# A change to a kernel

A Trainium2 kernel in raw Bass for eight cores. Each change is traced through the code before it is run; then its result is given, and at the end why.

## The inputs

From the reference program:

~~~python
D_MODEL = 1024
BATCH = 32
SEQ = 256
DEPTH = 4
DEC_BATCH = 4
DEC_SEQ = 1024
PAST_LEN = 256
GRID_W = 64
N_HEADS = 16
HEAD_DIM = D_MODEL // N_HEADS
WIN_ROWS_MAX = 8
WIN_COLS = 16
Q_COL_BLOCK = WIN_COLS
K_COL_BLOCK = 2 * WIN_COLS
CONV_WIDTH = 31
D_FF = 4 * D_MODEL
N_MIXERS = 2
N_ATTN = (DEPTH + 1) // 2
N_CONV = DEPTH // 2
RMS_EPS = 1e-6
LN_EPS = 1e-5
kernel_name = "hybrid_natten_conformer_flow_step"
def setup_inputs(seed: int = 0) -> dict:
    key = jax.random.key(seed)
    ks = jax.random.split(key, 21)
    d = D_MODEL
    def nrm(k, shape, s):
        return jax.random.normal(k, shape, jnp.float32) * s
    return {
        "x_prompt": nrm(ks[0], (BATCH, SEQ, d), 1.0),
        "x_sample": nrm(ks[1], (DEC_BATCH, DEC_SEQ, d), 1.0),
        "cache_k": nrm(ks[2], (DEC_BATCH, N_ATTN, PAST_LEN, N_HEADS, HEAD_DIM), 1.0),
        "cache_v": nrm(ks[3], (DEC_BATCH, N_ATTN, PAST_LEN, N_HEADS, HEAD_DIM), 1.0),
        "c": nrm(ks[4], (DEC_BATCH, d), 1.0),
        "c_ctx": nrm(ks[5], (d,), 1.0),
        "norm_g": 1.0 + nrm(ks[6], (DEPTH, 2, d), 0.02),
        "w_ada": nrm(ks[7], (DEPTH, d, 6 * d), 0.5 * d ** -0.5),
        "b_ada": nrm(ks[8], (DEPTH, 6 * d), 0.01),
        "w_qkv": nrm(ks[9], (N_ATTN, d, 3 * d), d ** -0.5),
        "w_o": nrm(ks[10], (N_ATTN, d, d), d ** -0.5),
        "rpb": nrm(ks[11], (N_ATTN, N_HEADS, 2 * WIN_ROWS_MAX - 1, 2 * WIN_COLS - 1), 0.1),
        "w_pw1": nrm(ks[12], (N_CONV, d, 2 * d), d ** -0.5),
        "w_dw": nrm(ks[13], (N_CONV, CONV_WIDTH, d), CONV_WIDTH ** -0.5),
        "b_dw": nrm(ks[14], (N_CONV, d), 0.01),
        "conv_ln_g": 1.0 + nrm(ks[15], (N_CONV, d), 0.02),
        "conv_ln_b": nrm(ks[16], (N_CONV, d), 0.01),
        "w_pw2": nrm(ks[17], (N_CONV, d, d), d ** -0.5),
        "w_up": nrm(ks[18], (DEPTH, d, D_FF), d ** -0.5),
        "w_down": nrm(ks[19], (DEPTH, D_FF, d), D_FF ** -0.5),
        "final_g": 1.0 + nrm(ks[20], (d,), 0.02),
    }
~~~

## The kernel

This version passes the check below. Parts that the changes do not touch are left out, as marked.

~~~python
import contextlib
import numpy as np
import concourse.bass as bass
import concourse.mybir as mybir
from concourse.bass_utils import run_bass_kernel_spmd
F32 = mybir.dt.float32
F32R = mybir.dt.float32r
BF16 = mybir.dt.bfloat16
U8 = mybir.dt.uint8
AF = mybir.ActivationFunctionType
ALU = mybir.AluOpType
D = 1024
TOK = 1536
NT = 3
DEPTH = 4
NEG = -30000.0
SEGP = 286
def piece_plan():
    plan = []
    for l in range(DEPTH):
        for j in range(12):
            plan.append(("ada", l, j))
# ... lines 23 to 40 left out
NPIECE = len(piece_plan())
PLAN = []
def tile_kf(w, f0, nf):
    return np.ascontiguousarray(
        w[:, f0:f0 + nf].reshape(8, 128, nf).transpose(1, 0, 2)).reshape(128, 8 * nf)
def build_wall(inp):
    wall = np.empty((NPIECE, 128, 4096), np.float32)
    for n, (kind, l, j) in enumerate(PLAN):
# ... lines 49 to 73 left out
VOFF = {}
# ... lines 75 to 80 left out
NV = _nv
def fm(v):
    return np.ascontiguousarray(np.asarray(v, np.float32).reshape(8, 128).T)
def row_start(r):
    return int(np.clip(r - 4, 0, 8))
def chunk_rows(c):
    out = []
    for rq in range(16):
        rs = row_start(rq)
        if rs <= 2 * c + 1 and rs + 7 >= 2 * c:
            out.append(rq)
    return out
# ... lines 93 to 135 left out
def build_ctab(inp):
    t = np.zeros((2, 128, 1152), np.float32)
    for i in range(2):
        w = np.asarray(inp["w_dw"][i], np.float32)
        tv = t[i].reshape(4, 32, 32, 9, 4)
        for fi in range(4):
            for d in range(9):
                for fo in range(4):
                    k = 4 * (d - 4) + fi - fo + 15
                    if 0 <= k < 31:
                        tv[fi, :, :, d, fo] = w[k].reshape(32, 32).T
    return t
def build_cst():
    m = np.zeros((128, 32), np.float32)
    p = np.arange(128)
    m[p, p % 32] = 1.0
    return m
NG, NTAU, PW, NWT = 32, 384, 432, 8
SMB, SQB = 6, 7
LNB = {0: (4, 5), 1: (SMB, SQB), 2: (4, 5)}
class Plan:
    def __init__(self):
        self.todo = {"pe": [], "act": [], "dve": [], "pool": [], "sp": []}
        self.count = {}
        self.at = {}
        self.freed = [None] * 8
        self.held = set()
        self.next_bank = 0
        self.n = {}
        self.loads = 0
        self.pieces = 0
        self.place = {}
        self.late = []
        self.later = []
        self.unfinished = []
    def add(self, engine, signal, kind, key, *more, by=1):
        self.todo[engine].append((kind, key) + more)
        self.count[signal] = self.count.get(signal, 0) + by
        self.at[(kind,) + key] = (signal, self.count[signal])
        return self.at[(kind,) + key]
    def turn(self, name):
        k = self.n.get(name, 0)
        self.n[name] = k + 1
        return k
    def bank(self, lo=0, hi=8):
        for _ in range(9):
            i = self.next_bank
            if i < lo or i >= hi:
                i = lo
            self.next_bank = i + 1
            if i not in self.held:
                return i, self.freed[i]
        assert False
    def load_piece(self, place, emptied=None):
        n = self.loads
        if n < NPIECE:
            self.loads += 1
            self.place[n] = place
            self.add("pool", f"ring{place}", "load", (n,), place, emptied, by=16)
    def take_piece(self, kind, l, j):
        n = self.pieces
        self.pieces += 1
        PLAN.append((kind, l, j))
        return n
    def drop_piece(self, n):
        self.load_piece(self.place[n], ("products", self.count["products"]))
    def tick(self, rate=1):
        for it in self.late:
            it[0] -= 1
        while self.late and self.late[0][0] <= 0:
            self.late.pop(0)[1]()
        for _ in range(rate):
            if self.later:
                self.later.pop(0)[1]()
    def flush(self):
        while self.late:
            self.late.pop(0)[1]()
        while self.later:
            self.later.pop(0)[1]()
    def want_normed(self, t):
        while any(it[1] == t for it in self.unfinished):
            if any(it[0] == t for it in self.later):
                self.later.pop(0)[1]()
            else:
                self.late.pop(0)[1]()
def slot_of(t):
    return 0 if t < 2 else 1
# ... lines 223 to 236 left out
def make_plan():
    p = Plan()
    at = p.at
# ... lines 240 to 248 left out
    def ada_piece(lo=0, hi=8):
        if not ada:
            return
        l, j = ada.pop(0)
        b, freed = p.bank(lo, hi)
        n = p.take_piece("ada", l, j)
        p.add("pe", "products", "ada", (l, j), n, b, freed)
        p.drop_piece(n)
        p.freed[b] = p.add("dve", "mods", "mods", (l, j), b)
        if j in (3, 9):
            p.add("dve", "mods", "coef", (l, j // 6))
    def norm_begin(l, k, banks=(5, 6, 7)):
        p.flush()
        nid = (l, k)
        for t in range(NT):
            p.unfinished.append((nid, t))
        p.held.update(banks)
        return {"nid": nid, "banks": banks, "cnt": [0] * NT}
    def norm_chunk(ctx, c, t, source, lag=3, over=None):
        l, k = ctx["nid"]
        s = p.turn("sq")
        p.add("act", "squares", "sq", (l, k, c, t), s, source, over)
        p.n["sq_slot", s] = ("nsum", l, k, c, t)
        p.late.append([lag, lambda: norm_sum(ctx, c, t, s)])
    def norm_sum(ctx, c, t, s):
        l, k = ctx["nid"]
        b = ctx["banks"][t]
        n = ctx["cnt"][t]
        ctx["cnt"][t] += 1
        p.add("pe", "products", "nsum", (l, k, c, t), s, b, n, p.freed[b] if n == 0 else None)
        if n == 7:
            m = p.turn("rstd")
            p.add("act", "rstd", "nln", (l, k, t), b, m)
            p.add("act", "rstd", "rstd", (l, k, t), b, m)
            p.n["rstd_slot", m] = ("rstd", l, k, t)
            for cc in range(8):
                p.later.append((t, lambda cc=cc: norm_out(ctx, cc, t)))
    def norm_out(ctx, c, t):
# ... lines 287 to 289 left out
        done = p.add("dve", "norm_mul", "nmul", (l, k, c, t), b, m)
# ... lines 291 to 296 left out
            p.add("act", "normed", "normed", (l, k, c, t), m, None)
        if c == 7:
            p.freed[b] = done
            p.held.discard(b)
            p.unfinished.remove((ctx["nid"], t))
    def dense(what, l, j, fc, t, n, ready):
        b, freed = p.bank()
        p.add("pe", "products", "dense", (what, l, j, fc, t), n, b, freed, ready)
        return b
    def residual(what, l, j, fc, t, fch, g0, b, ctx, lag):
        prod = ("oprod", l, fch, t) if what == "o" else ("dense", what, l, j, fc, t)
        p.freed[b] = p.add("dve", "resid", "resid", (what, l, j // 4 if what == "down" else 0, fch, t), prod, b, g0)
        if ctx is not None:
            norm_chunk(ctx, fch, t, p.freed[b], lag)
    def mlp(l, order):
# ... lines 312 to 342 left out
        for t in range(NT):
            for j in (6, 7):
                for fc in range(2):
                    b = dense("down", l, j, fc, t, last[j - 6], at["hid", l, 7, 3, t])
                    residual("down", l, j, fc, t, (j % 4) * 2 + fc, 40, b, ctx, 2)
                    p.tick(8)
        for n in last:
            p.drop_piece(n)
    def attention_tables(l):
        i = l // 2
        ended = ("products", p.count.get("products", 0)) if l else None
        p.add("pool", "ld_tab0", "tab", (i, 0), ended, by=16)
        p.add("pool", "ld_ck", "ck", (i,), by=16)
        p.add("pool", "ld_cv", "cv", (i,), by=16)
        p.add("pool", "ld_tab1", "tab", (i, 1), None, by=16)
    def attention(l, arriving=None):
# ... lines 359 to 367 left out
        def group(kind, key, n, ready, lo, hi, evac):
            state = {}
            def part(k0, k1):
                if k0 == 0:
                    state["b"], state["freed"] = p.bank(lo, hi)
                job = (n, state["b"], state["freed"], ready, k0, k1)
                if k1 < 8:
                    p.todo["pe"].append((kind, key) + job)
                else:
                    p.add("pe", "products", kind, key, *job)
                    evac(state["b"])
            return part
        def proj(m, hp, t, lo=0, hi=8):
            def evac(b):
                prod = ("proj", i, m, hp, t)
                if m == 0:
                    p.freed[b] = p.add("dve", "q_out", "q_out", (i, hp, t), prod, b)
                else:
                    s = p.turn("stage")
                    p.freed[b] = p.add("dve", "staged", "staged", (s,), prod, b)
                    p.add("pool", "kv_cast", "k_out", (i, hp, t), s)
                    p.n["stage_slot", s] = ("k_out", i, hp, t)
                    p.add("sp", f"kv{s % 4}", "kv_store", (s,), (i, hp, t), None, by=16)
            return group("proj", (i, m, hp, t), pieces["qk", hp // 2], ("normed", l, 0), lo, hi, evac)
        def vprod(j, blk, lo=0, hi=8):
            def evac(b):
                s = p.turn("stage")
                p.freed[b] = p.add("dve", "staged", "staged", (s,), ("vprod", i, j, blk), b)
                p.add("pool", "kv_cast", "v_out", (i, j, blk), s)
                p.n["stage_slot", s] = ("v_out", i, j, blk)
                p.add("sp", f"kv{s % 4}", "kv_store", (s,), None, (i, blk, j), by=16)
            return group("vprod", (i, j, blk), pieces["v", j], ("normed", l, 0), lo, hi, evac)
        def oprod(fch, t, lo=0, hi=8, ctx=None):
            def evac(b):
                residual("o", l, fch // 4, fch % 4, t, fch, 16, b, ctx, 2)
                if ctx is None:
                    stored = [at["kv_store", p.n["stage"] - 1 - m] for m in range(4)]
                    p.add("act", "squares", "sq_early", (l, fch), at["resid", "o", l, 0, fch, t], stored)
                    at["sq", l, 1, fch, t] = at["sq_early", l, fch]
            return group("oprod", (l, fch, t), pieces["o", fch // 4], at["att_out", i, 7, 4 * t // 2 + 1], lo, hi, evac)
        def whole(part):
            part(0, 8)
            p.tick(8)
        for t in range(NT):
            p.want_normed(t)
            parts = [proj(0, 0, t), proj(1, 0, t)]
# ... lines 414 to 419 left out
                        norm_chunk(arriving, c, t + 1, at["x", t + 1], 2)
                whole(part)
        p.drop_piece(pieces["v", 0])
        p.held.update(range(6))
        def ada_now():
            if ("ada", 0) in pieces and pieces["adas"]:
                n, la, ja = pieces["adas"].pop(0)
                b, freed = p.bank(6, 8)
                p.add("pe", "products", "ada", (la, ja), n, b, freed)
                p.drop_piece(n)
                p.freed[b] = p.add("dve", "mods", "mods", (la, ja), b)
                if ja in (3, 9):
                    p.add("dve", "mods", "coef", (la, ja // 6))
# ... lines 433 to 445 left out
        def scores(k):
            st = steps[k]
            b = 2 * (k % 2)
            p.add("pe", "products", "scores", (i, k), st, b, (p.freed[b], p.freed[b + 1]))
            if st["kind"] == "own":
                st["z"] = p.turn("z")
                for e in range(len(st["ent"])):
                    p.freed[b] = p.add("dve", "biased", "biased", (i, k, e), st, b, st["z"])
        def probs(k):
            st = steps[k]
            b = 2 * (k % 2)
            if st["kind"] == "own":
                p.add("act", "probs", "probs", (i, k), st, b, st["z"])
                p.n["z_slot", st["z"]] = ("probs", i, k)
            else:
                p.freed[b] = p.add("act", "probs", "probs", (i, k), st, b, None)
            p.freed[b + 1] = p.freed[b]
        def values(k):
            st = steps[k]
            p.add("pe", "products", "pv", (i, k), st, p.freed[st["bank"]] if st["first"] else None)
        def sums(k):
            st = steps[k]
            key = (i, st["hp"], st["blk"])
            if ("recip_at", st["bank"]) in p.n:
                p.n[("recip_before",) + key] = p.n["recip_at", st["bank"]]
            p.n["recip_at", st["bank"]] = ("att_out",) + key
            p.add("act", "recip", "sumln", key, k, st)
            p.add("act", "recip", "recip", (i, st["hp"], st["blk"]), st)
        def finish(k):
            st = steps[k]
            p.freed[st["bank"]] = p.add("dve", "att_out", "att_out", (i, st["hp"], st["blk"]), st)
# ... lines 477 to 547 left out
        for fch in range(8):
            p.late.append([2, lambda fch=fch: norm_sum(ctx, fch, 2, None)])
        for t in (0, 1):
            for fch in range(8):
                oprod(fch, t, 0, 8, ctx)(0, 8)
                p.tick(8)
        for j in range(2):
            p.drop_piece(pieces["o", j])
    def conv(l):
# ... lines 557 to 564 left out
        def build_w():
            g = built[0]
            if g < NG:
                built[0] += 1
                p.add("dve", "conv_w", "conv_w", (i, g), at.get(("conv", i, (g - NWT) // 4, 3)))
        def stats(ch):
            p.add("pe", "products", "cstat", (i, ch), [p.freed[SMB], p.freed[SQB]] if ch == 0 else [])
        def conv_chunk(ch):
            for f in range(4):
                b, freed = p.bank()
                p.add("pe", "products", "conv", (i, ch, f), b, freed)
                if f == 2 and sums:
                    stats(sums.pop(0))
                p.freed[b] = p.add("act", "conv_out", "conv_out", (i, ch, f), b)
                if f == 3:
                    p.add("dve", "conv_cp", "conv_cp", (i, ch))
                    p.add("act", "conv_sq", "conv_sq", (i, ch))
            sums.append(ch)
        for j in range(4):
            n = p.take_piece("pw1", l, j)
            for t in range(NT):
                p.want_normed(t)
                for fc in (0, 2, 1, 3):
# ... lines 588 to 593 left out
                        a = gbank[fc - 2]
                        p.freed[a] = p.add("dve", "glu", "glu", (i, j, fc - 2, t), s, a)
                        p.n["sig_slot", s] = ("glu", i, j, fc - 2, t)
                    p.tick(8)
                    if (j, t) >= (1, 0) and built[0] < 8 * j:
                        build_w()
            p.held.update((SMB, SQB))
            p.drop_piece(n)
            for side in range(2):
                p.add("dve", "halo", "halo", (i, j, side))
# ... lines 604 to 612 left out
        for _ in range(4):
            build_w()
        conv_chunk(6)
        conv_chunk(7)
        stats(sums.pop(0))
        p.add("act", "ln_stat", "lnmean", (i,))
        p.freed[SMB] = at["lnmean", i]
        p.add("act", "ln_stat", "lnmsq", (i,))
        p.freed[SQB] = p.add("dve", "ln_var", "lnvar", (i,))
        p.add("act", "ln_stat", "lnln", (i,))
        p.add("act", "ln_stat", "lnrstd", (i,))
        def ln_bcast(t):
            pm, pq = LNB[t]
            p.add("pe", "products", "lnb", (i, t, 0), pm, p.freed[pm])
            p.add("pe", "products", "lnb", (i, t, 1), pq, p.freed[pq])
            p.freed[pm] = p.add("act", "ln_copy", "ln_copy", (i, t, 0), pm)
            p.freed[pq] = p.add("act", "ln_copy", "ln_copy", (i, t, 1), pq)
        def ln_chunk(t, ch):
            engine = "pool" if ch in (2, 5, 7) else "dve"
            m = p.turn("ln_" + engine)
            p.add(engine, "ln_" + engine, "lnsub", (i, t, ch), m)
            p.add(engine, "ln_" + engine, "lnmul", (i, t, ch), m)
            p.add("act", "ln_out", "ln_out", (i, t, ch), m, engine)
            p.n["ln_slot", engine, m] = ("ln_out", i, t, ch)
        ns = [p.take_piece("pw2", l, j) for j in range(2)]
        ctx = norm_begin(l, 1, banks=(7, 6, 5))
        p.held.difference_update((5, 6))
        out_bank = {}
        def product(t, fch):
            out_bank[t, fch] = dense("pw2", l, fch // 4, fch % 4, t, ns[fch // 4], None)
        def gate(t, *chunks):
            for fch in chunks:
                b = out_bank[t, fch]
                done = ("pw2k", i, 7, fch) if t == 0 and fch < 4 else ("dense", "pw2", l, fch // 4, fch % 4, t)
                p.freed[b] = p.add("dve", "resid", "resid", ("pw2", l, 0, fch, t), done, b, 16)
                norm_chunk(ctx, fch, t, p.freed[b], 99)
        def sum_two():
            for _ in range(2):
                p.late.pop(0)[1]()
        ln_bcast(0)
        for ch in range(3):
            ln_chunk(0, ch)
        ln_bcast(1)
        ln_bcast(2)
        for ch in range(3, 8):
            ln_chunk(0, ch)
        for ch in range(8):
            ln_chunk(1, ch)
# ... lines 661 to 665 left out
        for fch in (4, 5, 6):
            product(0, fch)
        gate(0, 0, 1, 2, 3)
        product(0, 7)
        gate(0, 4, 5, 6, 7)
        for ch in range(8):
            ln_chunk(2, ch)
        for fch in range(7):
            product(1, fch)
            if 1 <= fch <= 4:
                sum_two()
        gate(1, 0)
        product(1, 7)
        gate(1, 1, 2, 3, 4, 5, 6, 7)
        p.want_normed(0)
        p.held.add(6)
        for fch in range(6):
# ... lines 683 to 691 left out
        for c, it in enumerate(p.late):
# ... lines 693 to 722 left out
class Waits:
    def __init__(self, engine, sems):
        self.engine, self.sems, self.seen = engine, sems, {}
    def wait_ge(self, name, value):
        if self.seen.get(name, 0) < value:
            self.seen[name] = value
            self.engine.wait_ge(self.sems[name], value)
def build_program():
    nc = bass.Bass("TRN2", target_bir_lowering=False)
    xT_d = nc.dram_tensor("xT", [D, TOK], F32, kind="ExternalInput").ap()
    wall_d = nc.dram_tensor("wall", [NPIECE, 128, 4096], F32, kind="ExternalInput").ap()
    vec_d = nc.dram_tensor("vecs", [128, NV], F32, kind="ExternalInput").ap()
    tab_d = nc.dram_tensor("tabs", [2, 8, 128, 2944], F32, kind="ExternalInput").ap()
    ckT_d = nc.dram_tensor("ckT", [2, D, 256], F32, kind="ExternalInput").ap()
    cv_d = nc.dram_tensor("cv", [2, 256, D], F32, kind="ExternalInput").ap()
    ct_d = nc.dram_tensor("ctab", [2, 128, 1152], F32, kind="ExternalInput").ap()
    cs_d = nc.dram_tensor("cst", [128, 32], F32, kind="ExternalInput").ap()
    yT_d = nc.dram_tensor("yT", [D, TOK], F32, kind="ExternalOutput").ap()
    kT_d = nc.dram_tensor("kTo", [2, D, TOK], F32, kind="ExternalOutput").ap()
    vo_d = nc.dram_tensor("vo", [2, TOK, D], F32, kind="ExternalOutput").ap()
    xT = nc.alloc_sbuf_tensor("xTs", [128, 8, TOK], F32)
    hT = nc.alloc_sbuf_tensor("hTs", [128, 8, TOK], BF16)
    vecs = nc.alloc_sbuf_tensor("vecs_s", [128, NV], F32)
    mods = [nc.alloc_sbuf_tensor(f"mod{n}", [128, 48, 2], F32) for n in range(2)]
    coefs = [nc.alloc_sbuf_tensor(f"coef{n}", [128, 2, 8, 2], F32) for n in range(2)]
    scond = nc.alloc_sbuf_tensor("scond", [128, 8, 2], BF16)
    cst = nc.alloc_sbuf_tensor("cst_s", [128, 32], BF16)
    wr = nc.alloc_sbuf_tensor("wr", [128, 1152], BF16)
    ones_b = nc.alloc_sbuf_tensor("onesb", [128, 128], BF16)
    sel = nc.alloc_sbuf_tensor("sel", [128, 128], F32)
    ring = [nc.alloc_sbuf_tensor(f"ring{i}", [128, 4096], BF16) for i in range(3)]
    big = nc.alloc_sbuf_tensor("big", [128, 77824], U8)
    scr = nc.alloc_sbuf_tensor("scr", [128, 30208], U8)
    psum = nc.alloc_psum_tensor("ps", [128, 4096], F32)
    ps = [psum[:, 512 * i:512 * i + 512] for i in range(8)]
    def cut(region, off, nbytes, dtype):
        return region[:, off:off + nbytes].bitcast(dtype)
    def V(name, n=1, j=0):
        o = VOFF[name] + j
        return vecs[:, o:o + n]
    def xs(c, t):
        return xT[:, c, t * 512:(t + 1) * 512]
    sq = [cut(scr, 1024 * n, 1024, BF16) for n in range(6)]
    nrstd = [cut(scr, 6144 + 2048 * n, 2048, F32) for n in range(2)]
    ntmp = [cut(scr, 10240 + 2048 * n, 2048, F32) for n in range(3)]
    nstg = [cut(scr, 16384 + 2048 * n, 2048, F32) for n in range(4)]
    hid = cut(big, 0, 16 * TOK * 2, BF16).rearrange("p (c t) -> p c t", c=16)
# ... lines 770 to 775 left out
    sq_early = [cut(big, 61440 + 1024 * n, 1024, BF16) for n in range(8)]
# ... lines 777 to 790 left out
    lnt = {"dve": [cut(big, tail + 2048 * n, 2048, F32) for n in range(2)],
           "pool": [cut(big, tail + 4096 + 2048 * n, 2048, F32) for n in range(2)]}
    lmean = cut(big, tail + 8192, 2048, F32)
    lrstd = cut(big, tail + 10240, 2048, F32)
    lcp = [cut(big, tail + 12288 + 2048 * n, 2048, F32) for n in range(6)]
    plan = make_plan()
    at, slot, place = plan.at, plan.n, plan.place
    n96 = 32 * NT
    def tensor_program(e, sems):
        w = Waits(e, sems)
        for job in plan.todo["pe"]:
            kind, key = job[0], job[1]
            if kind == "dense":
# ... lines 804 to 817 left out
                for kc in range(nk):
                    ins = e.matmul(ps[b], lhsT=wv[:, kc, fc * fw:(fc + 1) * fw],
                                   rhs=src[:, kc, t * 512:(t + 1) * 512],
                                   start=(kc == 0), stop=(kc == nk - 1))
                ins.then_inc(sems["products"], 1)
            elif kind == "ada":
                n, b, freed = job[2:]
# ... lines 825 to 828 left out
                for fc in range(4):
                    for kc in range(8):
                        ins = e.matmul(ps[b][:, fc * 2:fc * 2 + 2],
                                       lhsT=ring[place[n]][:, kc * 512 + fc * 128:kc * 512 + fc * 128 + 128],
                                       rhs=scond[:, kc, :], start=(kc == 0), stop=(kc == 7))
                ins.then_inc(sems["products"], 1)
            elif kind == "nsum":
                s, b, n, freed = job[2:]
                w.wait_ge(*at[("sq",) + key])
                w.wait_ge(*at["sel",])
                if freed:
                    w.wait_ge(*freed)
                squares = sq[s % 6] if s is not None else sq_early[key[2]]
                e.matmul(ps[b], lhsT=ones_b[:, :], rhs=squares[:, :],
                         start=(n == 0), stop=(n == 7)).then_inc(sems["products"], 1)
            elif kind in ("proj", "vprod", "oprod"):
                n, b, freed, ready, k0, k1 = job[2:]
# ... lines 846 to 868 left out
                if k1 == 8:
                    ins.then_inc(sems["products"], 1)
            elif kind == "scores":
                i, _ = key
# ... lines 873 to 902 left out
                ins.then_inc(sems["products"], 1)
            elif kind == "pv":
# ... lines 905 to 913 left out
                for ent in st["ent"]:
# ... lines 915 to 930 left out
                    for par in range(2):
                        ins = e.matmul(ps[b][64 * par:64 * par + 64, 256 + c0:256 + c0 + n],
                                       lhsT=ones_b[:, 0:64], rhs=pt[:, par, o:o + n], start=False, stop=True,
                                       skip_group_check=True)
                ins.then_inc(sems["products"], 1)
            elif kind == "conv":
                i, ch, f = key
# ... lines 938 to 945 left out
                for d in ds:
                    for q in range(4):
                        o = (d * 4 + f) * 32
                        ins = e.matmul(ps[b][32 * q:32 * q + 32, 0:NTAU],
                                       lhsT=wt[(4 * ch + q) % NWT][:, o:o + 32],
                                       rhs=s4[:, 4 * cl + q, :, d:d + 64],
                                       start=(d == ds[0]), stop=(d == ds[-1]))
                ins.then_inc(sems["products"], 1)
            elif kind == "cstat":
                i, ch = key
# ... lines 956 to 960 left out
                for half, b in ((0, SMB), (1, SQB)):
                    src = sqc[:, half * 1536:(half + 1) * 1536]
                    for t in range(NT):
                        ins = e.matmul(ps[b][32 * t:32 * t + 32, :], lhsT=ones_b[:, 0:32],
                                       rhs=src[:, t * 512:(t + 1) * 512],
                                       start=(ch == 0), stop=(ch == 7), skip_group_check=True)
                ins.then_inc(sems["products"], 1)
            elif kind == "lnb":
                i, t, which = key
                b, freed = job[2:]
                w.wait_ge(*at["lnrstd", i])
                if freed:
                    w.wait_ge(*freed)
                src = lrstd if which else lmean
                e.matmul(ps[b], lhsT=sel[32 * t:32 * t + 32, :], rhs=src[32 * t:32 * t + 32, :],
                         start=True, stop=True).then_inc(sems["products"], 1)
            elif kind == "pw2k":
                i, kc, fch = key
# ... lines 979 to 983 left out
                e.matmul(ps[fch][:, :], lhsT=ring[place[n]][:, kc * 512 + fch * 128:kc * 512 + fch * 128 + 128],
                         rhs=hT[:, kc, 0:512], start=(kc == 0), stop=(kc == 7)).then_inc(sems["products"], 1)
            else:
                assert False, kind
    def scalar_program(e, sems):
        w = Waits(e, sems)
        for job in plan.todo["act"]:
            kind, key = job[0], job[1]
            if kind == "cond":
                w.wait_ge(*at["vecs",])
                e.activation(out=scond[:, :, :].rearrange("p c s -> p (c s)"), in_=V("cond", 16),
                             func=AF.Silu).then_inc(sems["cond"], 1)
            elif kind == "sq":
                l, k, c, t = key
                s, source, over = job[2:]
                w.wait_ge(*source)
                if over:
                    w.wait_ge(*over)
                if ("sq_slot", s - 6) in slot:
                    w.wait_ge(*at[slot["sq_slot", s - 6]])
                e.activation(out=sq[s % 6][:, :], in_=xs(c, t), func=AF.Square).then_inc(sems["squares"], 1)
            elif kind == "sq_early":
                l, c = key
                source, stored = job[2:]
                w.wait_ge(*source)
                for store in stored:
                    w.wait_ge(*store)
                e.activation(out=sq_early[c][:, :], in_=xs(c, 2), func=AF.Square).then_inc(sems["squares"], 1)
            elif kind == "nln":
                l, k, t = key
                b, m = job[2:]
                w.wait_ge(*at["vecs",])
                w.wait_ge(*at["nsum", l, k, 7, t])
                if ("rstd_slot", m - 2) in slot:
                    w.wait_ge(*at[slot["rstd_slot", m - 2]])
                e.activation(out=nrstd[m % 2][:, :], in_=ps[b], func=AF.Ln, bias=V("epsr"),
                             scale=1.0 / D).then_inc(sems["rstd"], 1)
# ... lines 1021 to 1042 left out
            elif kind == "relu":
# ... lines 1044 to 1046 left out
                if ("relu_slot", u - 3) in slot:
                    w.wait_ge(*at[slot["relu_slot", u - 3]])
                e.activation(out=relu_t[u % 3][:, :], in_=ps[b], func=AF.Relu).then_inc(sems["relu"], 1)
            elif kind == "probs":
                i, k = key
# ... lines 1052 to 1056 left out
                if z is not None:
                    w.wait_ge(*at["biased", i, k, len(st["ent"]) - 1])
                    e.activation(out=pT[k % 4][:, :, 0:n], in_=zb[z % 2][:, :, 0:n],
                                 func=AF.Exp).then_inc(sems["probs"], 1)
                else:
                    w.wait_ge(*at["scores", i, k])
# ... lines 1063 to 1066 left out
                    else:
                        e.activation(out=pT[k % 4][:, :, :], in_=two, func=AF.Exp).then_inc(sems["probs"], 1)
            elif kind == "sumln":
                i, hp, blk = key
# ... lines 1071 to 1073 left out
                if ("recip_before",) + key in slot:
                    w.wait_ge(*at[slot[("recip_before",) + key]])
                e.activation(out=rcp[st["bank"] % 2][:, :], in_=ps[st["bank"]][:, 256:512],
                             func=AF.Ln).then_inc(sems["recip"], 1)
            elif kind == "recip":
                st = job[2]
# ... lines 1080 to 1082 left out
            elif kind == "sig":
# ... lines 1084 to 1087 left out
                if ("sig_slot", s - 2) in slot:
                    w.wait_ge(*at[slot["sig_slot", s - 2]])
                e.activation(out=sgt[s % 2][:, :], in_=ps[b], func=AF.Sigmoid).then_inc(sems["sig"], 1)
            elif kind == "conv_out":
                i, ch, f = key
                b = job[2]
                w.wait_ge(*at["conv", i, ch, f])
                e.activation(out=vv[:, ch, f::4], in_=ps[b][:, 0:NTAU], func=AF.Identity,
                             bias=V("bdw", 1, i * 8 + ch)).then_inc(sems["conv_out"], 1)
            elif kind == "conv_sq":
                i, ch = key
                w.wait_ge(*at["conv_out", i, ch, 3])
                if ch:
                    w.wait_ge(*at["cstat", i, ch - 1])
                e.activation(out=sqc[:, 1536:3072], in_=vv[:, ch, :], func=AF.Square).then_inc(sems["conv_sq"], 1)
            elif kind == "lnmean":
                w.wait_ge(*at["cstat", key[0], 7])
                e.activation(out=lmean[0:n96, :], in_=ps[SMB][0:n96, :], func=AF.Copy,
                             scale=1.0 / D).then_inc(sems["ln_stat"], 1)
            elif kind == "lnmsq":
                w.wait_ge(*at["lnmean", key[0]])
                e.activation(out=lnt["dve"][0][0:n96, :], in_=lmean[0:n96, :],
                             func=AF.Square).then_inc(sems["ln_stat"], 1)
            elif kind == "lnln":
                w.wait_ge(*at["lnvar", key[0]])
                e.activation(out=lrstd[0:n96, :], in_=lrstd[0:n96, :], func=AF.Ln,
                             bias=V("epsl")[0:n96]).then_inc(sems["ln_stat"], 1)
            elif kind == "lnrstd":
                w.wait_ge(*at["lnln", key[0]])
                e.activation(out=lrstd[0:n96, :], in_=lrstd[0:n96, :], func=AF.Exp,
                             scale=-0.5).then_inc(sems["ln_stat"], 1)
            elif kind == "ln_copy":
                i, t, which = key
                w.wait_ge(*at["lnb", i, t, which])
                e.activation(out=lcp[2 * t + which][:, :], in_=ps[job[2]][:, :],
                             func=AF.Copy).then_inc(sems["ln_copy"], 1)
            elif kind == "ln_out":
                i, t, ch = key
                m, engine = job[2:]
                w.wait_ge(*at["lnmul", i, t, ch])
                e.activation(out=hT[:, ch, t * 512:(t + 1) * 512], in_=lnt[engine][m % 2][:, :], func=AF.Silu,
                             scale=V("lng", 1, i * 8 + ch),
                             bias=V("lnb", 1, i * 8 + ch)).then_inc(sems["ln_out"], 1)
            else:
                assert False, kind
    def vector_program(e, sems):
        w = Waits(e, sems)
        for job in plan.todo["dve"]:
            kind, key = job[0], job[1]
            if kind == "q_out":
# ... lines 1138 to 1140 left out
                e.tensor_scalar(out=qb[hp % 2][:, t * 512:(t + 1) * 512], in0=ps[b], scalar1=0.125, scalar2=None,
                                op0=ALU.mult).then_inc(sems["q_out"], 1)
            elif kind == "mods":
                l, j = key
# ... lines 1145 to 1153 left out
            elif kind == "coef":
                l, k = key
                w.wait_ge(*at["mods", l, 3 + 6 * k])
                e.scalar_tensor_tensor(
                    out=coefs[l % 2][:, k, :, :], in0=mods[l % 2][:, 8 + 24 * k:16 + 24 * k, :], scalar=1.0,
                    in1=V("ng", 8, (l * 2 + k) * 8).unsqueeze(2).to_broadcast([128, 8, 2]),
                    op0=ALU.add, op1=ALU.mult).then_inc(sems["mods"], 1)
            elif kind == "nmul":
                l, k, c, t = key
# ... lines 1163 to 1211 left out
            elif kind == "att_out":
# ... lines 1213 to 1215 left out
                e.tensor_tensor(out=oT[:, hp, blk * 256:(blk + 1) * 256], in0=ps[st["bank"]][:, 0:256],
                                in1=rcp[st["bank"] % 2][:, :], op=ALU.mult).then_inc(sems["att_out"], 1)
            elif kind == "glu":
                i, j, cl, t = key
# ... lines 1220 to 1225 left out
                e.tensor_tensor(out=uv[:, cl, :, 2 * t:2 * t + 2, 4:68],
                                in0=ps[a][:, :].rearrange("p (s w f) -> p f s w", s=2, f=4),
                                in1=sgt[s % 2][:, :].rearrange("p (s w f) -> p f s w", s=2, f=4),
                                op=ALU.mult).then_inc(sems["glu"], 1)
            elif kind == "halo":
                i, j, side = key
# ... lines 1232 to 1235 left out
                e.tensor_scalar(out=out, in0=in0, scalar1=V("flag"), scalar2=None,
                                op0=ALU.mult).then_inc(sems["halo"], 1)
            elif kind == "conv_w":
                i, g = key
# ... lines 1240 to 1245 left out
                e.tensor_tensor(out=wt[g % NWT][:, :].rearrange("p (j c) -> p j c", j=36),
                                in0=cst[:, :].unsqueeze(1).to_broadcast([128, 36, 32]),
                                in1=wr[:, g * 36:(g + 1) * 36].unsqueeze(2).to_broadcast([128, 36, 32]),
                                op=ALU.mult).then_inc(sems["conv_w"], 1)
            elif kind == "conv_cp":
                i, ch = key
                w.wait_ge(*at["conv_out", i, ch, 3])
                if ch:
                    w.wait_ge(*at["cstat", i, ch - 1])
                e.tensor_copy(out=sqc[:, 0:1536], in_=vv[:, ch, :]).then_inc(sems["conv_cp"], 1)
            elif kind == "lnvar":
                w.wait_ge(*at["lnmsq", key[0]])
                e.scalar_tensor_tensor(out=lrstd[0:n96, :], in0=ps[SQB][0:n96, :], scalar=1.0 / D,
                                       in1=lnt["dve"][0][0:n96, :], op0=ALU.mult,
                                       op1=ALU.subtract).then_inc(sems["ln_var"], 1)
            elif kind == "lnsub":
                i, t, ch = key
                m = job[2]
                w.wait_ge(*at["ln_copy", i, t, 1])
                if ("ln_slot", "dve", m - 2) in slot:
                    w.wait_ge(*at[slot["ln_slot", "dve", m - 2]])
                e.tensor_tensor(out=lnt["dve"][m % 2][:, :], in0=vv[:, ch, t * 512:(t + 1) * 512],
                                in1=lcp[2 * t][:, :], op=ALU.subtract).then_inc(sems["ln_dve"], 1)
            elif kind == "lnmul":
                m = job[2]
                w.wait_ge(*at[("lnsub",) + key])
                e.tensor_tensor(out=lnt["dve"][m % 2][:, :], in0=lnt["dve"][m % 2][:, :],
                                in1=lcp[2 * key[1] + 1][:, :], op=ALU.mult).then_inc(sems["ln_dve"], 1)
            else:
                assert False, kind
    def pool_program(e, sems):
# ... lines 1277 to 1391 left out
    with contextlib.ExitStack() as st:
        sems = {name: st.enter_context(nc.semaphore(name)) for name in plan.count}
# ... lines 1394 to 1400 left out
_CACHE = {}
# ... lines 1402 to 1408 left out
    xs = inp["x_sample"].astype(np.float32, copy=False)
    roles = []
    for core in range(8):
# ... lines 1412 to 1421 left out
    for core in range(8):
# ... lines 1423 to 1444 left out
    for core in range(8):
# ... lines 1446 to 1462 left out
~~~

## The check

Each version is built for the chip and then run in the instruction-level simulator with its race detector on. The run must end, and the outputs must be finite and agree with the reference within bounds. A version can fail by a data race, a semaphore race, a deadlock, NaN or inf, wrong values, a read of memory that it has not written, or a refusal by the build. The simulator fills memory that was never written with NaN and refuses most reads of bytes that still belong to an earlier tile. The race detector takes semaphore waits and drains, with what follows from them, as order. Queue order serves between TensorE's matmuls and transposes, except in the row-tile case below; on another engine it does not order a compute instruction's write after an earlier compute instruction's read, whatever the distance. It also counts as data races, when nothing orders them, two engines on one PSUM bank and 32-partition quadrant, reads included; two matmuls from different row tiles of one tiling mode into one bank and quadrant; and two Pool instructions in which different Q7 cores both read or both write the same 16 partitions, the cores being counted from each operand's start partition. A wait on an engine's compute instruction covers its earlier compute instructions. Most reads of SBUF or PSUM bytes last written under another tensor's name are refused, padding included.

## Change 1, to the kernel above

~~~diff
--- before.py
+++ after.py
@@ -152,7 +152,7 @@
     return m
 NG, NTAU, PW, NWT = 32, 384, 432, 8
 SMB, SQB = 6, 7
-LNB = {0: (4, 5), 1: (SMB, SQB), 2: (4, 5)}
+LNB = {0: (4, 5), 1: (SMB, SQB), 2: (2, 3)}
 class Plan:
     def __init__(self):
         self.todo = {"pe": [], "act": [], "dve": [], "pool": [], "sp": []}
@@ -168,6 +168,7 @@
         self.late = []
         self.later = []
         self.unfinished = []
+        self.leaving = []
     def add(self, engine, signal, kind, key, *more, by=1):
         self.todo[engine].append((kind, key) + more)
         self.count[signal] = self.count.get(signal, 0) + by
@@ -199,7 +200,15 @@
         return n
     def drop_piece(self, n):
         self.load_piece(self.place[n], ("products", self.count["products"]))
+    def let_go(self):
+        for it in self.leaving:
+            self.held.discard(it[1])
+        del self.leaving[:]
     def tick(self, rate=1):
+        for it in self.leaving:
+            it[0] -= 1
+        while self.leaving and self.leaving[0][0] <= 0:
+            self.held.discard(self.leaving.pop(0)[1])
         for it in self.late:
             it[0] -= 1
         while self.late and self.late[0][0] <= 0:
@@ -259,6 +268,7 @@
             p.add("dve", "mods", "coef", (l, j // 6))
     def norm_begin(l, k, banks=(5, 6, 7)):
         p.flush()
+        p.let_go()
         nid = (l, k)
         for t in range(NT):
             p.unfinished.append((nid, t))
@@ -266,9 +276,10 @@
         return {"nid": nid, "banks": banks, "cnt": [0] * NT}
     def norm_chunk(ctx, c, t, source, lag=3, over=None):
         l, k = ctx["nid"]
-        s = p.turn("sq")
+        mine = l % 2 and k == 1
+        s = p.turn("sq_conv" if mine else "sq")
         p.add("act", "squares", "sq", (l, k, c, t), s, source, over)
-        p.n["sq_slot", s] = ("nsum", l, k, c, t)
+        p.n["sq_slot", mine, s] = ("nsum", l, k, c, t)
         p.late.append([lag, lambda: norm_sum(ctx, c, t, s)])
     def norm_sum(ctx, c, t, s):
         l, k = ctx["nid"]
@@ -297,7 +308,7 @@
             p.add("act", "normed", "normed", (l, k, c, t), m, None)
         if c == 7:
             p.freed[b] = done
-            p.held.discard(b)
+            p.leaving.append([5, b])
             p.unfinished.remove((ctx["nid"], t))
     def dense(what, l, j, fc, t, n, ready):
         b, freed = p.bank()
@@ -345,7 +356,7 @@
                 for fc in range(2):
                     b = dense("down", l, j, fc, t, last[j - 6], at["hid", l, 7, 3, t])
                     residual("down", l, j, fc, t, (j % 4) * 2 + fc, 40, b, ctx, 2)
-                    p.tick(8)
+                    p.tick(3)
         for n in last:
             p.drop_piece(n)
     def attention_tables(l):
@@ -407,7 +418,7 @@
             return group("oprod", (l, fch, t), pieces["o", fch // 4], at["att_out", i, 7, 4 * t // 2 + 1], lo, hi, evac)
         def whole(part):
             part(0, 8)
-            p.tick(8)
+            p.tick(2)
         for t in range(NT):
             p.want_normed(t)
             parts = [proj(0, 0, t), proj(1, 0, t)]
@@ -420,6 +431,7 @@
                         norm_chunk(arriving, c, t + 1, at["x", t + 1], 2)
                 whole(part)
         p.drop_piece(pieces["v", 0])
+        p.let_go()
         p.held.update(range(6))
         def ada_now():
             if ("ada", 0) in pieces and pieces["adas"]:
@@ -550,7 +562,7 @@
         for t in (0, 1):
             for fch in range(8):
                 oprod(fch, t, 0, 8, ctx)(0, 8)
-                p.tick(8)
+                p.tick(2)
         for j in range(2):
             p.drop_piece(pieces["o", j])
     def conv(l):
@@ -594,9 +606,10 @@
                         a = gbank[fc - 2]
                         p.freed[a] = p.add("dve", "glu", "glu", (i, j, fc - 2, t), s, a)
                         p.n["sig_slot", s] = ("glu", i, j, fc - 2, t)
-                    p.tick(8)
+                    p.tick(2)
                     if (j, t) >= (1, 0) and built[0] < 8 * j:
                         build_w()
+            p.let_go()
             p.held.update((SMB, SQB))
             p.drop_piece(n)
             for side in range(2):
@@ -613,6 +626,7 @@
         for _ in range(4):
             build_w()
         conv_chunk(6)
+        p.add("act", "warm", "warm", (i, 0))
         conv_chunk(7)
         stats(sums.pop(0))
         p.add("act", "ln_stat", "lnmean", (i,))
@@ -621,17 +635,21 @@
         p.freed[SQB] = p.add("dve", "ln_var", "lnvar", (i,))
         p.add("act", "ln_stat", "lnln", (i,))
         p.add("act", "ln_stat", "lnrstd", (i,))
+        p.add("act", "warm", "warm", (i, 1))
         def ln_bcast(t):
             pm, pq = LNB[t]
             p.add("pe", "products", "lnb", (i, t, 0), pm, p.freed[pm])
             p.add("pe", "products", "lnb", (i, t, 1), pq, p.freed[pq])
-            p.freed[pm] = p.add("act", "ln_copy", "ln_copy", (i, t, 0), pm)
-            p.freed[pq] = p.add("act", "ln_copy", "ln_copy", (i, t, 1), pq)
+            p.add("act", "ln_copy", "ln_copy", (i, t, 0), pm)
+            p.add("act", "ln_copy", "ln_copy", (i, t, 1), pq)
         def ln_chunk(t, ch):
             engine = "pool" if ch in (2, 5, 7) else "dve"
             m = p.turn("ln_" + engine)
             p.add(engine, "ln_" + engine, "lnsub", (i, t, ch), m)
-            p.add(engine, "ln_" + engine, "lnmul", (i, t, ch), m)
+            done = p.add(engine, "ln_" + engine, "lnmul", (i, t, ch), m)
+            if engine == "dve":
+                for b in LNB[t]:
+                    p.freed[b] = done
             p.add("act", "ln_out", "ln_out", (i, t, ch), m, engine)
             p.n["ln_slot", engine, m] = ("ln_out", i, t, ch)
         ns = [p.take_piece("pw2", l, j) for j in range(2)]
@@ -650,11 +668,10 @@
             for _ in range(2):
                 p.late.pop(0)[1]()
         ln_bcast(0)
-        for ch in range(3):
+        for ch in range(4):
             ln_chunk(0, ch)
         ln_bcast(1)
-        ln_bcast(2)
-        for ch in range(3, 8):
+        for ch in range(4, 8):
             ln_chunk(0, ch)
         for ch in range(8):
             ln_chunk(1, ch)
@@ -667,16 +684,20 @@
             product(0, fch)
         gate(0, 0, 1, 2, 3)
         product(0, 7)
+        p.held.update(LNB[2])
+        ln_bcast(2)
         gate(0, 4, 5, 6, 7)
         for ch in range(8):
             ln_chunk(2, ch)
-        for fch in range(7):
+        for fch in range(5):
             product(1, fch)
-            if 1 <= fch <= 4:
+            if fch >= 1:
                 sum_two()
-        gate(1, 0)
-        product(1, 7)
-        gate(1, 1, 2, 3, 4, 5, 6, 7)
+        gate(1, 0, 1, 2)
+        for fch in (5, 6, 7):
+            product(1, fch)
+        gate(1, 3, 4, 5, 6, 7)
+        p.held.difference_update(LNB[2])
         p.want_normed(0)
         p.held.add(6)
         for fch in range(6):
@@ -749,6 +770,7 @@
     cst = nc.alloc_sbuf_tensor("cst_s", [128, 32], BF16)
     wr = nc.alloc_sbuf_tensor("wr", [128, 1152], BF16)
     ones_b = nc.alloc_sbuf_tensor("onesb", [128, 128], BF16)
+    warm = nc.alloc_sbuf_tensor("warm", [128, 1], F32)
     sel = nc.alloc_sbuf_tensor("sel", [128, 128], F32)
     ring = [nc.alloc_sbuf_tensor(f"ring{i}", [128, 4096], BF16) for i in range(3)]
     big = nc.alloc_sbuf_tensor("big", [128, 77824], U8)
@@ -763,6 +785,7 @@
     def xs(c, t):
         return xT[:, c, t * 512:(t + 1) * 512]
     sq = [cut(scr, 1024 * n, 1024, BF16) for n in range(6)]
+    sq_conv = [cut(scr, 16384 + 1024 * n, 1024, BF16) for n in range(12)]
     nrstd = [cut(scr, 6144 + 2048 * n, 2048, F32) for n in range(2)]
     ntmp = [cut(scr, 10240 + 2048 * n, 2048, F32) for n in range(3)]
     nstg = [cut(scr, 16384 + 2048 * n, 2048, F32) for n in range(4)]
@@ -838,7 +861,10 @@
                 w.wait_ge(*at["sel",])
                 if freed:
                     w.wait_ge(*freed)
-                squares = sq[s % 6] if s is not None else sq_early[key[2]]
+                if s is None:
+                    squares = sq_early[key[2]]
+                else:
+                    squares = sq_conv[s % 12] if key[0] % 2 and key[1] == 1 else sq[s % 6]
                 e.matmul(ps[b], lhsT=ones_b[:, :], rhs=squares[:, :],
                          start=(n == 0), stop=(n == 7)).then_inc(sems["products"], 1)
             elif kind in ("proj", "vprod", "oprod"):
@@ -968,7 +994,7 @@
             elif kind == "lnb":
                 i, t, which = key
                 b, freed = job[2:]
-                w.wait_ge(*at["lnrstd", i])
+                w.wait_ge(*at["lnrstd" if which else "lnmean", i])
                 if freed:
                     w.wait_ge(*freed)
                 src = lrstd if which else lmean
@@ -999,9 +1025,12 @@
                 w.wait_ge(*source)
                 if over:
                     w.wait_ge(*over)
-                if ("sq_slot", s - 6) in slot:
-                    w.wait_ge(*at[slot["sq_slot", s - 6]])
-                e.activation(out=sq[s % 6][:, :], in_=xs(c, t), func=AF.Square).then_inc(sems["squares"], 1)
+                mine = l % 2 and k == 1
+                squares = sq_conv if mine else sq
+                if ("sq_slot", mine, s - len(squares)) in slot:
+                    w.wait_ge(*at[slot["sq_slot", mine, s - len(squares)]])
+                e.activation(out=squares[s % len(squares)][:, :], in_=xs(c, t),
+                             func=AF.Square).then_inc(sems["squares"], 1)
             elif kind == "sq_early":
                 l, c = key
                 source, stored = job[2:]
@@ -1100,13 +1129,20 @@
                 if ch:
                     w.wait_ge(*at["cstat", i, ch - 1])
                 e.activation(out=sqc[:, 1536:3072], in_=vv[:, ch, :], func=AF.Square).then_inc(sems["conv_sq"], 1)
+            elif kind == "warm":
+                i, which = key
+                w.wait_ge(*at["vecs",])
+                if 2 * i + which:
+                    w.wait_ge("warm", 2 * i + which)
+                e.activation(out=warm[:, :], in_=V("epsl"),
+                             func=AF.Silu if which else AF.Ln).then_inc(sems["warm"], 1)
             elif kind == "lnmean":
                 w.wait_ge(*at["cstat", key[0], 7])
                 e.activation(out=lmean[0:n96, :], in_=ps[SMB][0:n96, :], func=AF.Copy,
                              scale=1.0 / D).then_inc(sems["ln_stat"], 1)
             elif kind == "lnmsq":
                 w.wait_ge(*at["lnmean", key[0]])
-                e.activation(out=lnt["dve"][0][0:n96, :], in_=lmean[0:n96, :],
+                e.activation(out=lcp[5][0:n96, :], in_=lmean[0:n96, :],
                              func=AF.Square).then_inc(sems["ln_stat"], 1)
             elif kind == "lnln":
                 w.wait_ge(*at["lnvar", key[0]])
@@ -1256,21 +1292,24 @@
             elif kind == "lnvar":
                 w.wait_ge(*at["lnmsq", key[0]])
                 e.scalar_tensor_tensor(out=lrstd[0:n96, :], in0=ps[SQB][0:n96, :], scalar=1.0 / D,
-                                       in1=lnt["dve"][0][0:n96, :], op0=ALU.mult,
+                                       in1=lcp[5][0:n96, :], op0=ALU.mult,
                                        op1=ALU.subtract).then_inc(sems["ln_var"], 1)
             elif kind == "lnsub":
                 i, t, ch = key
                 m = job[2]
-                w.wait_ge(*at["ln_copy", i, t, 1])
+                pm = LNB[t][0]
+                w.wait_ge(*at["lnb", i, t, 0])
+                w.wait_ge(*at["conv_out", i, ch, 3])
                 if ("ln_slot", "dve", m - 2) in slot:
                     w.wait_ge(*at[slot["ln_slot", "dve", m - 2]])
                 e.tensor_tensor(out=lnt["dve"][m % 2][:, :], in0=vv[:, ch, t * 512:(t + 1) * 512],
-                                in1=lcp[2 * t][:, :], op=ALU.subtract).then_inc(sems["ln_dve"], 1)
+                                in1=ps[pm][:, :], op=ALU.subtract).then_inc(sems["ln_dve"], 1)
             elif kind == "lnmul":
                 m = job[2]
                 w.wait_ge(*at[("lnsub",) + key])
+                w.wait_ge(*at["ln_copy", key[0], key[1], 1])
                 e.tensor_tensor(out=lnt["dve"][m % 2][:, :], in0=lnt["dve"][m % 2][:, :],
-                                in1=lcp[2 * key[1] + 1][:, :], op=ALU.mult).then_inc(sems["ln_dve"], 1)
+                                in1=ps[LNB[key[1]][1]][:, :], op=ALU.mult).then_inc(sems["ln_dve"], 1)
             else:
                 assert False, kind
     def pool_program(e, sems):
~~~

### Trace

1. The diff, hunk by hunk.
 - `LNB[2]` moves from banks (4, 5) to (2, 3).
 - `leaving`, `let_go` and `tick`: a norm bank leaves `held` five ticks after its norm, or at `let_go`. This is planning only.
 - `norm_chunk`: squares of odd layers with k = 1 use counter `sq_conv` and 12 slots at scr 16384.
 - Tick rates fall from 8 to 3 or 2 in four places.
 - `let_go` is called in `norm_begin`, `attention` and `conv`.
 - `warm`: two tiny ACT activations per conv, a new [128,1] F32 tensor and a new semaphore.
 - `ln_bcast`: `freed` is no longer set by the copies. `ln_chunk` sets it from the DVE `lnmul`.
 - Order: four chunks before `ln_bcast(1)`; `ln_bcast(2)` goes after `product(0, 7)`; the t = 1 products and gates are regrouped.
 - `lnb` which = 0 waits on `lnmean` instead of `lnrstd`.
 - `lnmsq` and `lnvar` use `lcp[5]` instead of `lnt["dve"][0]`.
 - DVE `lnsub` and `lnmul` read PSUM banks `LNB[t]` instead of `lcp`. `ln_copy` on ACT stays.

2. `warm`. `sems` is built from `plan.count`, so `p.add("act", "warm", ...)` creates the semaphore. For i = 0 the jobs are (0,0) without a warm wait and (0,1) waiting for 1; for i = 1 they wait for 2 and 3. Each prior value comes from an earlier ACT job, so no wait is circular. The input `V("epsl")` is ordered by the `vecs` wait, and the output is written and never read. The repeated write is ordered by the wait. The growth is 4 bytes per partition of data. Closed.

3. `sq_conv`. 16384 + 12·1024 = 28672 ≤ 30208, so it is in bounds. Slots: s = 0 and s = 11 have no predecessor in the first conv. s = 12 waits on `slot["sq_slot", True, 0]`, an `nsum`. The writer and `nsum` select the same buffer by `l % 2 and k == 1`. Can a slot cycle deadlock? t = 0 gives s = 0..7; `gate(1, 0, 1, 2)` gives s = 8..10, then s = 11..15. s = 12 needs the `nsum` of s = 0, which the first `sum_two()` at fch = 1 has put on PE before the products it depends on. No cycle. The range overlaps `nstg`, 16384 to 24576; who else uses scr above 24576 is left out, and the staging lines are partly left out.

4. `sum_two`. `gate(0, ...)` appends 8 entries to `late`. At fch = 1, 2, 3, 4 two are popped, 8 in all, before `gate(1, 0, 1, 2)` appends more. The counts agree.

5. `lcp[5]` for the variance. ACT `lnmsq` writes it, and DVE `lnvar` waits for `lnmsq`. The later overwrite is `ln_copy` (t = 2, which = 1). It waits on `lnb` (2,1), which waits on `lnrstd`, which waits on `lnln`, which waits on `lnvar`. Write after read is ordered.

6. `lnb` with which = 0. `lmean` is complete after `lnmean`, so the operand is ready. For t = 0 it writes bank 4, freed by earlier work. For t = 1 it writes bank 6, whose last planned user is `lnmean` and is waited. Bank 7 is freed by `lnvar`. A `start=True` matmul then overwrites. Closed.

7. Freed banks. `p.freed[b] = done` takes the latest DVE `lnmul`. That instruction waits on `ln_copy` (t,1), which on ACT follows `ln_copy` (t,0). So the next PE writer of the bank is behind both copies and the DVE reads. Dropping the ACT entries of `freed` costs nothing here. `ln_bcast(2)` on banks 2 and 3 takes `freed` from the residuals of `gate(0, 0, 1, 2, 3)`, planned just before it.

8. The shared bank reads. ACT runs `ln_copy`: `w.wait_ge(*at["lnb", i, t, which])`, then reads `ps[job[2]]`. DVE runs `lnsub`: `w.wait_ge(*at["lnb", i, t, 0])`, `w.wait_ge(*at["conv_out", i, ch, 3])`, a slot wait, then `in1=ps[pm][:, :]`. For which = 0 both name the same bank and all 128 partitions. Does anything order one behind the other? The Trainium skill's PSUM page states that two different engines on one bank and quadrant collide even when both only read.

9. t = 1 first, by slots. DVE chunks are 0, 1, 3, 4, 6, so t = 0 takes m = 0..4 and t = 1 takes m = 5..9. `lnsub` (1,0) has m = 5 and waits on slot 3, `ln_out` (0,4). ACT order is `ln_copy` (0,0), (0,1), `ln_out` (0,0..3), `ln_copy` (1,0), (1,1), `ln_out` (0,4). A wait on `ln_out` (0,4) covers both t = 1 copies. So for t = 1 the reads are ordered.

10. t = 0, conv i = 0. `lnsub` (0,0) has m = 0, and no slot −2 exists. Its waits are `lnb` (0,0) and `conv_out` of chunk 0. ACT's queue is `lnmean`, `lnmsq`, `lnln`, `lnrstd`, `warm`, `ln_copy` (0,0). `lnb` (0,0) needs only `lnmean`, so DVE may read bank 4 once `lnvar` has been issued, with no wait on the copy. In the other direction `ln_copy` (0,0) waits on `lnb` (0,0) and follows `lnrstd`; that chain reaches DVE only at `lnvar`, before `lnsub`. Neither read is behind the other. The first ACT dependence of DVE, `w.wait_ge(*at["ln_copy", key[0], key[1], 1])`, stands in `lnmul`, after `lnsub`.

11. Could an earlier DVE wait already cover the copy? Jobs before `lnsub` (0,0) on DVE end with `lnvar`, whose newest ACT value is `lnmsq`. The conv jobs wait on still older ACT work. None can cover `ln_copy` (0,0). For the second conv m = 15, and slot 13 is an `ln_out` of the first conv, also too old. `lnsub` (0,1) is issued behind the wait in `lnmul` (0,0), so only the first subtraction of the group is exposed.

12. t = 2. m = 10 waits on slot 8, `ln_out` (1,4). All `ln_chunk(1, ch)` entries precede `ln_bcast(2)` on ACT, so this wait does not cover `ln_copy` (2,0). The residuals of `gate(0, 4, 5, 6, 7)` stand between on DVE and wait on products according to their plan entries; the residual body is left out. `lnsub` (2,0) and `ln_copy` (2,0) on bank 2 therefore have no printed order either.

13. `lnmul` and which = 1. It waits for `ln_copy` (t,1) and reads that bank afterwards. One PSUM input and one SBUF input make both new DVE instructions legal. `vv` is read behind the `conv_out` wait.

14. Weighing. The expected failure is an unordered ACT and DVE read of bank 4 in the first conv, `ln_copy` (0,0) against `lnsub` (0,0), with a second pair on bank 2 at t = 2. The timing may keep the first pair apart, because `lnln`, `lnrstd` and `warm` come between. The stated detector takes semaphores as order, though, and counts reads. Nothing printed points to a deadlock, a wrong value or a refusal earlier. The forecast is a data race on a PSUM bank.

Verdict before the run: it fails with a data race (chance of passing: 12 in 100).

### Result

The version failed with a data race.

~~~text
PsumBankConflict: PSUM bank conflict (core 0): Activation READ(ps) and the earlier DVE READ(ps) both use PSUM bank 4, partitions 0-31, and nothing orders them: the earlier instruction is DVE instruction #622 and engine Activation is only synchronized with DVE instructions through #621.
Prior Instruction I-23080 : DVE TensorTensor out=[dt.float32@big_set+12288:[[19456, 128], [1, 512]]] in=[dt.float32@big_set:[[19456, 128], [1, 512]], dt.float32@ps_set+2048:[[4096, 128], [1, 512]]] op=AluOpType.subtract  update:S[ln_dve]++1
Current Instruction I-19371 : ACT Activation out=[dt.float32@big_set+15360:[[19456, 128], [1, 512]]] in=[dt.float32@ps_set+2048:[[4096, 128], [1, 512]], 0, 1, 0] func=ActivationFunctionType.Copy  update:S[ln_copy]++1
~~~

## Trying a fix

Step 10 found it: on bank 4, DVE #622 is `lnsub` (0,0), and the Activation read is `ln_copy` (0,0), synchronized only through #621. Step 12's bank 2 pair shares the slip. `lnsub` must wait for the copy; one line serves every t and keeps the direct PSUM read.

~~~diff
--- before.py
+++ after.py
@@ -1299,5 +1299,5 @@
                 m = job[2]
                 pm = LNB[t][0]
-                w.wait_ge(*at["lnb", i, t, 0])
+                w.wait_ge(*at["ln_copy", i, t, 0])
                 w.wait_ge(*at["conv_out", i, ch, 3])
                 if ("ln_slot", "dve", m - 2) in slot:
~~~

The copy waits for `lnb` (t,0), so the new wait supplies both the matmul result and the order between the two reads, for t = 0, 1 and 2. `lnmul` already waits for the second copy. The copy depends only on DVE work planned earlier, so no cycle arises. The remaining risk is a hidden second fault: the `sq_conv` overlap in scratch, or bank choices under the delayed release, both partly resting on left-out lines. Chance of passing: 85 in 100.

The patched version passed the check.

The run confirms that the new wait orders the two readers, and that the `sq_conv` range and the delayed bank release hide no second fault in the simulator; the patched version was not run on a chip. The patch cures the fault. It gives up `lnsub`'s overlap with the first copy, which for t = 0 stands behind `lnln`, `lnrstd` and `warm` on ACT. Bank 2's own need for the wait was not run alone.

## Why change 1 failed

The deciding rule is in the check and in the Trainium skill's PSUM page: two engines on one bank and quadrant collide, reads included. In the original kernel `lnsub` waited on `ln_copy` (t,1) and read `lcp`, so DVE never read the broadcast from PSUM.

The page measures ScalarE-read with VectorE-read collisions as errors with wrong data, so on a chip an overlap of the two can raise the error and spoil what they read. Whether they would overlap here was not run; `lnln`, `lnrstd` and `warm` may separate them.

The trace in hindsight. Step 10 decided it, with step 8's rule and step 11's check that no earlier DVE wait covers the copy.

One wording in step 10 is false: "The first ACT dependence of DVE" stands in `lnmul`. `lnsub` already waits on ACT through `conv_out`; the `lnmul` wait is the first that covers the copy. The finding stands.

Recounts hold: m = 5 to slot 3, `ln_out` (0,4); m = 10 to slot 8, `ln_out` (1,4); m = 15 to slot 13.

The t = 2 pair on bank 2 in step 12 was not reported, since the detector stopped earlier. The patched version has it ordered, as the new wait covers every t. Steps 3 and 12 rested partly on left-out lines.

To carry over. When a DVE operand moves from an SBUF copy to the PSUM bank that ACT still copies out, check that waits, direct or through other work, put one of the two reads behind the other, in either direction. It is not enough that both wait on the matmul, because ACT and DVE reads of one bank and quadrant at the same time collide too.
